# A change to a kernel

A Trainium2 kernel in raw Bass. Each change is traced through the code before it is run; then its result is given, and at the end why.

## The inputs

From the reference program:

~~~python
D_MODEL = 2048
BATCH = 1
SEQ = 512
DEPTH = 1
DEC_BATCH = 1
DEC_SEQ = 32
PAST_LEN = 1024
CHUNK = 64
Q_BLOCK = 128
D_MIX = D_MODEL
ATT_WIDTH = D_MIX // 2
ML_WIDTH = D_MIX - ATT_WIDTH
ATT_HEADS = 8
ATT_DV = ATT_WIDTH // ATT_HEADS
ATT_DQK = ATT_DV // 2
ML_HEADS = 8
ML_DK = ML_WIDTH // ML_HEADS
ML_DV = ML_WIDTH // ML_HEADS
CONV_W = 4
D_FF = 4 * D_MODEL
EPS = 1e-6
N_IN = 3 * ATT_WIDTH + 4 * ML_WIDTH + 2 * ML_HEADS
kernel_name = 'hymba_diffattn_mlstm_stream_step'
_drawn_inputs = setup_inputs
def setup_inputs(seed: int = 0) -> dict:
    key = jax.random.key(seed)
    ks = jax.random.split(key, 24)
    nrm = lambda kk, shape, s: s * jax.random.normal(kk, shape, jnp.float32)
    b_gates = jnp.concatenate([nrm(ks[12], (DEPTH, ML_HEADS), 0.1),
                               3.0 + nrm(ks[13], (DEPTH, ML_HEADS), 0.1)], axis=-1)
    return {
        'x_prompt': nrm(ks[0], (BATCH, SEQ, D_MODEL), 1.0),
        'x_sample': nrm(ks[1], (DEC_BATCH, DEC_SEQ, D_MODEL), 1.0),
        'cache_k': nrm(ks[2], (DEPTH, DEC_BATCH, PAST_LEN, ATT_HEADS, 2 * ATT_DQK), 1.0),
        'cache_v': nrm(ks[3], (DEPTH, DEC_BATCH, PAST_LEN, ATT_HEADS, ATT_DV), 1.0),
        'state_C': nrm(ks[4], (DEPTH, DEC_BATCH, ML_HEADS, ML_DK, ML_DV), 0.1),
        'state_n': nrm(ks[5], (DEPTH, DEC_BATCH, ML_HEADS, ML_DK), 0.1),
        'state_m': nrm(ks[6], (DEPTH, DEC_BATCH, ML_HEADS), 0.5),
        'state_conv': nrm(ks[7], (DEPTH, DEC_BATCH, CONV_W - 1, 2 * ML_WIDTH), 1.0),
        'norm1_w': 1.0 + nrm(ks[8], (DEPTH, D_MODEL), 0.02),
        'w_in': nrm(ks[9], (DEPTH, D_MODEL, N_IN), D_MODEL ** -0.5),
        'conv_w': nrm(ks[10], (DEPTH, CONV_W, 2 * ML_WIDTH), CONV_W ** -0.5),
        'conv_b': nrm(ks[11], (DEPTH, 2 * ML_WIDTH), 0.02),
        'b_gates': b_gates,
        'q_norm_w': 1.0 + nrm(ks[14], (DEPTH, ATT_DQK), 0.02),
        'k_norm_w': 1.0 + nrm(ks[15], (DEPTH, ATT_DQK), 0.02),
        'lambda_qk': nrm(ks[16], (DEPTH, 4, ATT_DQK), 0.1),
        'att_norm_w': 1.0 + nrm(ks[17], (DEPTH, ATT_DV), 0.02),
        'ml_norm_w': 1.0 + nrm(ks[18], (DEPTH, ML_DV), 0.02),
        'w_out': nrm(ks[19], (DEPTH, D_MIX, D_MODEL), D_MIX ** -0.5),
        'norm2_w': 1.0 + nrm(ks[20], (DEPTH, D_MODEL), 0.02),
        'w_up': nrm(ks[21], (DEPTH, D_MODEL, D_FF), D_MODEL ** -0.5),
        'w_down': nrm(ks[22], (DEPTH, D_FF, D_MODEL), D_FF ** -0.5),
    }
def setup_inputs(seed=0):
    import zlib
    import numpy as np
    out = dict(_drawn_inputs(seed))
    spreads = {}
    factors = {'q_norm_w': 5.559,
     'k_norm_w': 3.015,
     'att_norm_w': 5.625,
     'ml_norm_w': 8.0,
     'norm2_w': 3.427}
    for name, (base, spread) in spreads.items():
        noise = np.random.default_rng([zlib.crc32(name.encode()), seed]).standard_normal(out[name].shape)
        drawn = base * np.exp(spread * noise) if base else spread * noise
        out[name] = __import__('jax').numpy.asarray(drawn.astype(out[name].dtype))
    for name, factor in factors.items():
        out[name] = (out[name] * factor).astype(out[name].dtype)
    return out
~~~

## The kernel

This version passes the check below. Parts that the changes do not touch are left out, as marked.

~~~python
from contextlib import ExitStack
import concourse.bass as bass
from concourse import mybir
D_MODEL, SEQ, DEC, PAST = 2048, 512, 32, 1024
HEADS, DK, DQK = 8, 128, 64
D_FF = 4 * D_MODEL
CONV_W = 4
EPS = 1e-6
LAM_INIT = 0.2
P = 128
T = SEQ + DEC
HB = T // 2
KT = D_MODEL // P
NCH = SEQ // P
# ... lines 15 to 32 left out
U_OUT = U_HEAD + ROUNDS
U_END = U_OUT + KT
# ... lines 35 to 40 stand in the diff
SPLIT = [t for h in range(HEADS) for t in (h, HEADS + h)]
OUT_TILE = [8, 9, 10, 0, 1, 2, 3, 4, 5, 6, 11, 12, 13, 14, 15, 7]
# ... lines 43 to 48 left out
HI_PLACE = {t: i for t, i in zip(MIX_LAST + EARLY_TILES, LAST_PLACES[0:2] + tuple(OTHERS[:EARLY]))}
LO_PLACE = {t: i for t, i in zip(MIX_LAST + EARLY_TILES, LAST_PLACES[2:4] + tuple(OTHERS[EARLY:]))}
X2_FIRST = KT - TWICE
OFF = [0, 128, 384, 768]
AW = 1280
SAMPLE_KQ = 256 + P
ATO = {0: 0, 1: 512, 3: 896, 2: 1024}
SB = (PAST + DEC) // 3
BIG = 1e30
LN_MAX = 2.0 ** 63
GR = 40
# ... lines 60 to 67 left out
S_BG = S_MN + 1
S_M0 = S_BG + 1
S_SC = S_M0 + 1
S_LQ = S_SC + 2 * HEADS * PAD
S_ALL = S_LQ + 4 * DQK
ACT_LINKS = 7
N_CONSTS = 24
# ... lines 75 to 81 stand in the diff
PLACE = (0, 1, 3, 4, 5, 2, 6)
STARTS = (True, True, True, True, False, True, False)
FREE_AFTER = (-3, -2, 0, 1, 2, -1, 3)
LO_AT = (2, 3, 4, 5, 6, 0, 1)
# ... lines 86 to 106 left out
    def __init__(self, first, per=0, reg=None):
        self.first, self.per, self.reg = first, per, reg
# ... lines 109 to 124 left out
def build(nc, xT, wstream, wpairs, smalls, kcT, vc, c0, yT, k_out, v_out, st_out, m_out, conv_out):
# ... lines 126 to 128 left out
    with ctx:
# ... lines 130 to 133 left out
        sm = sb("sm", [P, S_ALL])
# ... lines 135 to 149 left out
        with nc.sbuf_tensor("under_forms", [P, F_BYTES // 4], f32):
            with (nc.sbuf_tensor("wa", [P, 4, BW], f32) as wa, nc.sbuf_tensor("ws", [P, 3, BW], f32) as ws,
# ... lines 152 to 167 left out
        psum = ctx.enter_context(nc.psum_tensor("psum", [P, 8, 512], f32))
# ... lines 169 to 176 left out
        pp = psum[:, 4:8, :]
# ... lines 178 to 188 left out
        hid_dram = nc.dram_tensor("hidden_forms", [PAIRS, P, 7, HB], f32, kind="Internal").ap()
# ... lines 190 to 211 left out
        with phase_a:
            def sa(name, shape, dt=f32):
                return phase_a.enter_context(nc.sbuf_tensor(name, shape, dt))
# ... lines 215 to 220 left out
            mk_ident = sa("mk_ident", [P, CW + P])
            mk_T, ident = mk_ident[:, 0:CW], mk_ident[:, CW:CW + P]
            mq_T = sa("mq_T", [P, CW])
            with nc.sbuf_tensor("v_hi", [P, NCH + 1, DK], f32r) as v_hi:
                pass
            v_tok, kw_tok = sa("v_tok", [P, NCH + 1, DK]), sa("kw_tok", [P, NCH + 1, DK])
            v_aug = sa("v_aug", [P, NCH + 1, DK + 1])
            with nc.sbuf_tensor("big_r", [P, 3, AW], f32r) as big_r:
                pass
            big = sa("big", [P, 3, AW])
# ... lines 231 to 235 left out
            low, high = slice(0, 64), slice(64, 128)
            at_hi, at_lo = big_r[:, 2, :], big_r[:, 0, :]
            s_prob = big[0:64, 1, 0:PAST + DEC]
# ... lines 239 to 248 stand in the diff
                pass
            kc_lo = cache_r[:, 0, :]
            vc_hi, vc_lo = (cache_r[:, i, 0:PAST] for i in range(2))
            kc_sb, vc_sb = sa("kc_sb", [P, PAST + DEC]), sa("vc_sb", [P, PAST // P, DK])
            kc_hi = big_r[:, 1, 0:PAST + DEC]
            q_s_hi, q_s_lo = sa("q_s_hi", [P, 2 * DEC], f32r), sa("q_s_lo", [P, 2 * DEC], f32r)
            att_T = mk_T[:, 0:T]
            neg_max, sums, inv = sa("neg_max", [P, 2, NCH]), sa("sums", [P, 2, NCH]), sa("inv", [P, 2, NCH])
            s_max, s_sum, s_inv = sa("s_max", [64, 1]), sa("s_sum", [64, 1]), sa("s_inv", [64, 1])
            blk_r = sa("blk_r", [P, P], f32r)
            stack4 = sa("stack4", [P, DEC])
            causal = sa("causal", [P, P])
            g_col, ws_col = sa("g_col", [P, NCH + 1, HEADS]), sa("ws_col", [P, NCH + 1, HEADS])
            conv_sb = sa("conv_sb", [P, 2 * HEADS, 2, PAD])
# ... lines 263 to 269 stand in the diff
            gates_exp, cols_done, cols_ready = sem("gates_exp"), sem("cols_done"), sem("cols_ready")
# ... lines 271 to 273 left out
            kv_stored, st_stored = sem("kv_stored"), sem("st_stored")
# ... lines 275 to 278 left out
            tok_done, tok_act, decay_sum, decay_ready = (sem("tok_done"), sem("tok_act"),
                                                                  sem("decay_sum"), sem("decay_ready"))
# ... lines 281 to 284 left out
            at_done, at_ready, pt_ready, pv_done = sem("at_done"), sem("at_ready"), sem("pt_ready"), sem("pv_done")
# ... lines 286 to 336 left out
            def _(sp):
# ... lines 338 to 349 left out
                sp.dma_start(sm[:, S_CW:], smalls[:, S_CW:]).then_inc(smalls_loaded, 16)
# ... lines 351 to 433 left out
            def _(pool):
# ... lines 435 to 465 left out
                def dma_after_waits(dst, src, done):
                    pool.wait_ge(smalls_loaded, 16)
                    pool.dma_start(dst, src).then_inc(done, 16)
                def load_head(p, first):
                    if not first:
                        pool.wait_ge(s_y_done, p.v)
                    dma_after_waits(kc_sb[:, 0:PAST], kcT[bass.ds(p.v, 1)].rearrange("a p n -> p (a n)"), cache_loaded)
# ... lines 473 to 477 left out
                    pool.dma_start(vc_sb[:], vc[bass.ds(p.v, 1)].rearrange("a p t n -> p (a t) n")).then_inc(cache_loaded, 16)
                    pool.dma_start(c0_sb[:], c0[bass.ds(p.v, 1)].rearrange("a p n -> p (a n)")).then_inc(c0_loaded, 16)
                    for r, row in enumerate((decay, wi_row, en_row)):
                        pool.dma_start(row[:], rows_dram[r, bass.ds(p.v, 1), :].to_broadcast([P, T])).then_inc(rows_loaded, 16)
                def store_head(p):
                    pool.wait_ge(qk_ready, (p + 1).v)
                    dma_after_waits(k_out[bass.ds(p.v, 1)].rearrange("a p n -> p (a n)"), k_T[:], kv_stored)
                    nc.gpsimd.memset(q_lo[64:128, 0, :].bitcast(f32), 0.0)
                    nc.gpsimd.memset(q_lo[0:64, 1, :].bitcast(f32), 0.0).then_inc(q_lo_cleared, 1)
# ... lines 487 to 493 stand in the diff
                    pool.dma_start(rows_dram[1], gates[6][0:HEADS, :]).then_inc(rows_stored, 16)
                    pool.dma_start(rows_dram[2], tmp[0][0:HEADS, :]).then_inc(rows_stored, 16)
                    pool.dma_start(m_out, m_end[:]).then_inc(stored, 16)
# ... lines 497 to 519 left out
                def load_hidden(t, first=False):
# ... lines 521 to 524 left out
                    src = hid_dram[bass.ds(k.v, 1)].rearrange("a p f t -> p (a f) t")
                    pool.dma_start(hid[:, b, 0:7, :], src).then_inc(hid_loaded[b], 16)
                def hidden_forms(p):
# ... lines 528 to 537 left out
                    nc.gpsimd.tensor_tensor(h[:, 1, :], h[:, 6, :], h[:, 2, :], ALU.add).then_inc(term_ready, 1)
# ... lines 539 to 554 left out
                def add_tile(t, o, n, ready, added):
# ... lines 556 to 560 left out
                    pool.dma_start(yT[:, bass.ds((o * 2 + n).v, 1), :].rearrange("p a t -> p (a t)"),
                                   cbuf[:, n, :, :].rearrange("p b t -> p (b t)"), accum_op=ALU.add).then_inc(added, 16)
# ... lines 563 to 583 left out
            def _(pe):
# ... lines 585 to 611 left out
                def post(p):
# ... lines 613 to 616 left out
                    def to_tokens():
                        pe.wait_ge(silu_ready, (p + 1).v)
                        pe.wait_ge(qk_rstd, (p + 1).v)
                        for n_, (src, at0) in enumerate(((v_T, SEQ), (mk_T, CS), (mv_T, SEQ))):
                            for c in range(NCH):
                                nc.tensor.transpose(pp[:, n_, c * P:(c + 1) * P], src[:, c * P:(c + 1) * P], ident[:])
                            last = nc.tensor.transpose(pp[0:DEC, 3, n_ * P:(n_ + 1) * P], src[:, at0:at0 + DEC], ident[:])
                        last.then_inc(tok_done, 1)
                    def scores(m):
                        def piece():
                            if m == 0:
                                pe.wait_ge(q_lo_cleared, (p + 1).v)
                                pe.wait_ge(qk_lo, (p + 1).v)
                                pe.wait_ge(tok_act, (p + 1).v)
# ... lines 631 to 636 stand in the diff
                                nc.tensor.matmul(pp[:, i, 0:n], q_hi[:, m, i * P:(i + 1) * P], k_split[:, m, 0:n],
                                                 start=True, stop=False, skip_group_check=True)
                                last = nc.tensor.matmul(pp[:, i, 0:n], q_lo[:, m, i * P:(i + 1) * P], k_split[:, m, 0:n],
                                                        start=False, stop=True, skip_group_check=True)
                            last.then_inc(scores_done, 1)
# ... lines 642 to 652 stand in the diff
                                o = ATO[j] + (i - j) * P
# ... lines 654 to 656 left out
                    def values():
                        pe.wait_ge(at_ready, (p + 1).v)
                        pe.wait_ge(pt_ready, (p + 1).v)
                        pe.wait_ge(at_lo_ready, (p + 1).v)
                        for j in range(NCH - 1):
                            keys = slice(ATO[j], ATO[j] + SEQ - j * P)
                            for n_, (v, a) in enumerate(((v_hi, at_hi), (v_hi, at_lo), (v_lo, at_hi))):
                                nc.tensor.matmul(pp[:, 0, j * P:SEQ], v[:, j, :], a[:, keys], start=j == 0 and n_ == 0, stop=False)
# ... lines 665 to 673 stand in the diff
                        pe.wait_ge(att_ready, (p + 1).v)
# ... lines 675 to 679 left out
                                                        start=n_ == 0, stop=n_ == 2)
# ... lines 681 to 691 stand in the diff
                        pe.wait_ge(den_pair_ready, (p + 1).v)
                        sum_rows(ones_r[:], (den_pair,), 2).then_inc(h_done, 1)
                    def sample_transpose():
# ... lines 695 to 699 left out
                        nc.tensor.transpose(pp[0:DEC, 3, 0:64], s_prob[:, PAST:PAST + DEC], ident[0:64, 0:64]).then_inc(s_pt_done, 1)
# ... lines 701 to 709 left out
                    def sample_out():
                        pe.wait_ge(s_pair_ready, (p + 1).v)
                        nc.tensor.matmul(pp[:, 3, 0:DEC], s_pair, stack4[:], start=True, stop=True).then_inc(s_out_done, 1)
# ... lines 713 to 894 left out
            def _(act):
# ... lines 896 to 903 left out
                def rsqrt(out, src, n_, wait_sem, wait_value, done):
                    act.wait_ge(wait_sem, wait_value)
                    nc.scalar.activation(two(out[:]), src, ACT.Ln, scale=1.0 / n_, bias=eps_ap).then_inc(act_self, 1)
                    self_n[0] = self_n[0] + 1
                    act.wait_ge(act_self, self_n[0].v)
                    nc.scalar.activation(out[:], out[:], ACT.Exp, scale=-0.5).then_inc(done, 1)
# ... lines 910 to 925 left out
                act.dma_start(sm[:, 0:S_CW], smalls[:, 0:S_CW]).then_inc(norm_loaded, 16)
# ... lines 927 to 943 left out
                nc.scalar.activation(lam4[:, 2:4], lam4[:, 0:2], ACT.Exp).then_inc(lam_exp, 1)
# ... lines 945 to 947 left out
                def gates_exp_stage():
# ... lines 949 to 952 left out
                    nc.scalar.activation(gates[2][0:HEADS, :], gates[2][0:HEADS, :], ACT.Exp, scale=-1.0).then_inc(act_self, 1)
                    self_n[0] = self_n[0] + 1
                    act.wait_ge(act_self, self_n[0].v)
                    nc.scalar.activation(gates[2][0:HEADS, :], gates[2][0:HEADS, :], ACT.Ln, bias=1.0).then_inc(gates_lf, 1)
# ... lines 957 to 965 stand in the diff
                def post(p):
                    k_self = [0]
                    def own(ins):
                        k_self[0] += 1
                        ins.then_inc(post_self, 1)
                        act.wait_ge(post_self, (p * ACT_LINKS + k_self[0]).v)
                    def inverse(row, given, value, done):
                        act.wait_ge(given, value)
                        own(nc.scalar.activation(row, row, ACT.Ln))
                        nc.scalar.activation(row, row, ACT.Exp, scale=-1.0).then_inc(done, 1)
                    def s0():
# ... lines 977 to 984 left out
                        nc.scalar.activation(tmp[2][:, SEQ:T], mk_T[:, CS:CW], ACT.Exp, scale=-1.0).then_inc(conv_exp, 1)
                        act.wait_ge(conv_ready, (p * 2 + 2).v)
                        nc.scalar.activation(tmp[3][:, 0:SEQ], mq_T[:, 0:SEQ], ACT.Exp, scale=-1.0)
                        nc.scalar.activation(tmp[3][:, SEQ:T], mq_T[:, CS:CW], ACT.Exp, scale=-1.0).then_inc(conv_exp, 1)
# ... lines 989 to 991 left out
                    def s1():
# ... lines 993 to 996 left out
                        nc.scalar.activation(tmp[1][:], tmp[1][:], ACT.Exp, scale=-0.5).then_inc(qk_rstd, 1)
# ... lines 998 to 1003 left out
                    def s2():
# ... lines 1005 to 1007 left out
                        for c in range(NCH):
                            nc.scalar.activation(kw_tok[:, c, :], pp[:, 1, c * P:(c + 1) * P], ACT.Copy,
                                                 scale=ws_col[:, c, bass.ds(p.v, 1)])
                        nc.scalar.activation(v_aug[:, 0:NCH, 0:DK], pp[:, 2, :].rearrange("p (c d) -> p c d", c=NCH), ACT.Copy)
                        nc.scalar.activation(v_tok[0:DEC, NCH, :], pp[0:DEC, 3, 0:P], ACT.Copy)
                        nc.scalar.activation(v_aug[0:DEC, NCH, 0:DK], pp[0:DEC, 3, 2 * P:3 * P], ACT.Copy)
                        nc.scalar.activation(kw_tok[0:DEC, NCH, :], pp[0:DEC, 3, P:2 * P], ACT.Copy,
# ... lines 1015 to 1023 stand in the diff
                        def stage():
# ... lines 1025 to 1027 left out
                            for i in range(NCH):
                                w = (i + 1) * P
                                last = nc.scalar.activation(prob[m][:, OFF[i]:OFF[i] + w], pp[:, i, 0:w], ACT.Exp,
                                                            bias=neg_max[:, m, i:i + 1], accum_out=sums[:, m, i:i + 1])
                            last.then_inc(probs_ready, 1)
                        return stage
                    def s5():
# ... lines 1035 to 1037 left out
                        act.wait_ge(pt_ready, (p + 1).v)
# ... lines 1039 to 1046 left out
                    def s7():
                        act.wait_ge(den_ready, (p + 1).v)
                        nc.scalar.activation(tmp[0][low, :], den[high], ACT.Copy).then_inc(den_half, 1)
# ... lines 1050 to 1055 left out
                    def s8():
# ... lines 1057 to 1062 left out
                        nc.scalar.activation(mo_T[:], mo_T[:], ACT.Exp, scale=-1.0).then_inc(o_exp, 1)
# ... lines 1064 to 1068 left out
                    def s10():
                        act.wait_ge(s_pv_done, (p + 1).v)
                        own(nc.scalar.activation(two(tmp[0][:]), pp[:, 0:2, 0:HB], ACT.Ln, scale=1.0 / DK, bias=eps_ap))
                        nc.scalar.activation(tmp[0][:], tmp[0][:], ACT.Exp, scale=-0.5).then_inc(ml_rstd, 1)
# ... lines 1073 to 1077 left out
                    def s12():
                        act.wait_ge(att_ms_done, (p + 1).v)
                        own(nc.scalar.activation(two(tmp[1][:]), pp[:, 0:2, 0:HB], ACT.Ln, scale=1.0 / DK, bias=eps_ap))
                        nc.scalar.activation(tmp[1][:], tmp[1][:], ACT.Exp, scale=-0.5).then_inc(att_rstd, 1)
# ... lines 1082 to 1094 left out
                def prologue(h):
                    for n_ in range(PER_HEAD):
# ... lines 1097 to 1101 left out
                        if n_ == 5:
# ... lines 1103 to 1106 left out
                            nc.scalar.activation(ws_col[0:DEC, NCH, :], pp[0:DEC, 1, 32:40], ACT.Copy).then_inc(cols_ready, 1)
# ... lines 1108 to 1114 left out
                def scale(j):
# ... lines 1116 to 1123 left out
                def wp_split(p, i):
                    src, done, value = ((wa[:, A11, :], wa_loaded[A11], 16), (ws[:, S_2, :], s2_ready, 1),
# ... lines 1126 to 1135 left out
                    nc.scalar.activation(wp_hi[:, SLOT[i], :], src, ACT.Copy).then_inc(wp_hi_ready, 1)
# ... lines 1137 to 1164 left out
                for r in range(4 * KT):
# ... lines 1166 to 1175 left out
                    if r == FIRST_LOAD:
                        act.wait_ge(stored, 32)
                        act.wait_ge(kv_stored, 32 * HEADS)
                        act.wait_ge(st_stored, 16 * HEADS)
# ... lines 1180 to 1323 left out
            def _(dve):
# ... lines 1325 to 1346 left out
                def x_add(k):
                    dve.wait_ge(x_sq, k + 1)
                    nc.vector.tensor_tensor(acc[:], acc[:], squares[k % 4][:], ALU.add).then_inc(x_acc, 1)
# ... lines 1350 to 1378 left out
                link(nc.vector.scalar_tensor_tensor(out=neg_lam[:], in0=lam4[:, 3:4], scalar=-LAM_INIT, in1=lam4[:, 2:3],
                                                    op0=ALU.add, op1=ALU.subtract))
                link(nc.vector.tensor_copy(lam_sel[32:64, :], neg_lam[32:64, :]))
                def gates_evac():
                    dve.wait_ge(rstd_ready, 1)
                    link(nc.vector.tensor_tensor(gates[0][0:GR, :], gates[0][0:GR, :], rstd[0:GR, :], ALU.mult))
                    nc.vector.tensor_scalar(gates[1][0:HEADS, :], gates[0][32:GR, :], sm[32:GR, S_BG:S_BG + 1], None,
                                            ALU.add).then_inc(gates_raw, 1)
                    link(nc.vector.tensor_scalar(gates[0][0:HEADS, :], gates[0][0:HEADS, :], sm[0:HEADS, S_BG:S_BG + 1], None, ALU.add))
                def gates_scan_stage():
                    z, b, g, M, m = (gates[i][0:HEADS, :] for i in (1, 3, 0, 4, 5))
# ... lines 1390 to 1406 stand in the diff
                        nc.vector.tensor_scalar(nm_end[:, c:c + 1], M[:, hi - 1:hi], -1.0, None, ALU.mult)
                    nc.vector.tensor_copy(m_end[:, 0:1], m[:, SEQ - 1:SEQ])
                    nc.vector.tensor_copy(m_end[:, 1:2], m[:, T - 1:T]).then_inc(gates_scan, 1)
                OUTS = {K_: k_raw, Q_: q_raw, V_: v_T, MV: mv_T, MO: mo_T}
                def evac(h, n_, slot=None):
                    u = h * PER_HEAD + (U_HEAD + n_)
                    src = group(u.mod(2) if slot is None else slot)
# ... lines 1414 to 1420 left out
                    if n_ in OUTS:
                        nc.vector.tensor_tensor(two(OUTS[n_][:]), src, two(rstd[:]), ALU.mult).then_inc(out_taken, 1)
# ... lines 1423 to 1429 left out
                    nc.vector.tensor_tensor(dst[:, CS + PAD:UW], src[:, 1, SEQ - HB:HB], rstd[:, SEQ:T], ALU.mult).then_inc(out_taken, 1)
                def post(p):
                    k_links = [0]
                    def own(ins):
                        k_links[0] += 1
                        ins.then_inc(post_dve, 1)
                        dve.wait_ge(post_dve, (p * DVE_LINKS + k_links[0]).v)
# ... lines 1437 to 1466 left out
                    def silu_one(e, n_):
                        dve.wait_ge(conv_exp, (p * 2 + n_).v)
                        nc.vector.tensor_scalar(e[:], e[:], 1.0, LN_MAX, ALU.add, ALU.min).then_inc(silu_den, 1)
# ... lines 1470 to 1475 left out
                    def s0b():
# ... lines 1477 to 1479 left out
                        silu(tmp[3], mq_T, 1.0, 2).then_inc(silu_ready, 1)
                    def s1():
# ... lines 1482 to 1486 left out
                        nc.vector.scalar_tensor_tensor(out=q_raw[:], in0=q_raw[:], scalar=qn8[:], in1=tmp[1][:],
                                                       op0=ALU.mult, op1=ALU.mult).then_inc(qk_ready, 1)
                        dve.wait_ge(qk_ready, (p + 1).v)
                        nc.vector.tensor_copy(q_s[0:64, 0:DEC], q_raw[0:64, SEQ:T])
                        own(nc.vector.tensor_copy(q_s[64:128, DEC:2 * DEC], q_raw[64:128, SEQ:T]))
                        decay_exponents()
                        dve.wait_ge(qk_hi, (p + 1).v)
                        for m in range(2):
                            h, other = slice(64 * m, 64 * m + 64), slice(64 - 64 * m, 128 - 64 * m)
# ... lines 1496 to 1498 left out
                                                           ALU.subtract)
# ... lines 1500 to 1507 stand in the diff
                        for i in range(NCH):
                            w = (i + 1) * P
                            last = nc.vector.memset(pp[0:64, i, w - 64:w], -BIG)
                        own(last)
# ... lines 1512 to 1521 left out
                    def s4():
                        maxima(1)
                        dve.wait_ge(probs_ready, (p * 2 + 1).v)
                        own(nc.vector.reciprocal(inv[:, 0, :], sums[:, 0, :]))
                        for i in range(NCH):
# ... lines 1527 to 1532 stand in the diff
                        for i in range(NCH):
                            s = slice(OFF[i], OFF[i] + (i + 1) * P)
                            last = nc.vector.scalar_tensor_tensor(out=prob[0][:, s], in0=prob[1][:, s], scalar=inv[:, 1, i:i + 1],
                                                                  in1=prob[0][:, s], op0=ALU.mult, op1=ALU.add)
# ... lines 1537 to 1546 stand in the diff
                        nc.vector.tensor_tensor(at_lo[:, 0:ATO[3]], flat(pp[:, 0:2, :])[:, 0:ATO[3]],
                                                at_hi[:, 0:ATO[3]].bitcast(f32), ALU.subtract).then_inc(at_lo_ready, 1)
# ... lines 1549 to 1551 left out
                    def s6():
                        dve.wait_ge(pv_done, (p + 1).v)
                        dve.wait_ge(c0_loaded, ((p + 1) * 16).v)
# ... lines 1555 to 1577 stand in the diff
                        fold(den, tmp[0][:], den_pair).then_inc(den_pair_ready, 1)
                        dve.wait_ge(s_scores_done, (p + 1).v)
# ... lines 1580 to 1582 left out
                        own(nc.vector.reciprocal(s_inv[:], s_sum[:]))
                        own(nc.vector.tensor_tensor(s_inv[:], s_inv[:], lam_sel[:], ALU.mult))
                        nc.vector.tensor_scalar(s_prob, s_prob, s_inv[:], None, ALU.mult).then_inc(s_probs_ready, 1)
# ... lines 1586 to 1588 left out
                    def s8():
# ... lines 1590 to 1593 left out
                        nc.vector.tensor_tensor(tmp[3][:, SEQ:T], pp[:, 1, P - DEC:P], tmp[2][:, SEQ:T], ALU.mult).then_inc(h_ready, 1)
                        dve.wait_ge(o_exp, (p + 1).v)
                        nc.vector.tensor_scalar(mo_T[:], mo_T[:], 1.0, LN_MAX, ALU.add, ALU.min).then_inc(o_den, 1)
# ... lines 1597 to 1605 left out
                    def s10():
                        dve.wait_ge(s_y_done, (p + 1).v)
                        nc.vector.tensor_reduce(s_pair, pp[:, 2, 0:2 * P].rearrange("p (a n) -> p n a", a=2), axis=AX.X,
                                                op=ALU.add).then_inc(s_pair_ready, 1)
# ... lines 1610 to 1613 left out
                        nc.vector.tensor_tensor(res[:, bass.ds((p + HEADS).v, 1), :].rearrange("p a b -> p (a b)"),
                                                tmp[3][:], mo_T[:], ALU.mult).then_inc(mix_ready, 1)
# ... lines 1616 to 1618 left out
                    def s12():
                        dve.wait_ge(att_rstd, (p + 1).v)
                        nc.vector.scalar_tensor_tensor(out=res[:, bass.ds(p.v, 1), :].rearrange("p a b -> p (a b)"),
                                                       in0=att_T, scalar=an8[:], in1=tmp[1][:],
                                                       op0=ALU.mult, op1=ALU.mult).then_inc(mix_ready, 1)
# ... lines 1624 to 1664 left out
                def wp_lo_part(p, i):
                    dve.wait_ge(wp_hi_ready, split_count(p, i).v)
                    src = (wa[:, A11, :], ws[:, S_2, :], ws[:, S_1, :], ws[:, S_3, :], wa[:, A12, :], wa[:, A22, :],
# ... lines 1668 to 1686 left out
                def sum_1(p):
# ... lines 1688 to 1690 left out
                    nc.vector.tensor_tensor(ws[:, S_1, :], wa[:, A21, :], wa[:, A22, :], ALU.add).then_inc(s1_ready, 1)
                def sum_2(p):
# ... lines 1693 to 1695 left out
                    nc.vector.tensor_tensor(ws[:, S_2, :], wa[:, A11, :], ws[:, S_1, :], ALU.add).then_inc(s2_ready, 1)
                def sum_3(p):
                    reused(p, 3)
                    nc.vector.tensor_tensor(ws[:, S_3, :], wa[:, A11, :], wa[:, A21, :], ALU.add).then_inc(s3_ready, 1)
                def sum_4(p):
                    dve.wait_ge(wp_lo_ready, split_count(p, 1).v)
                    nc.vector.tensor_tensor(ws[:, S_2, :], ws[:, S_2, :], wa[:, A12, :], ALU.add).then_inc(s4_ready, 1)
                head_steps(prologue, both)
                def add_square(j):
# ... lines 1705 to 1709 left out
                    nc.vector.tensor_tensor(acc[:], acc[:], tmp[j % 3][:], ALU.add).then_inc(x_acc, 1)
# ... lines 1711 to 1755 left out
                def plain_c(p, a, b, bank, count, done):
# ... lines 1757 to 1760 left out
                    nc.vector.scalar_tensor_tensor(out=cbuf[:, a, b, :], in0=bank, scalar=0.0, in1=rstd[:, b * HB:(b + 1) * HB],
                                                   op0=ALU.max, op1=ALU.mult).then_inc(done, 1)
# ... lines 1763 to 1768 left out
                nc.vector.tensor_tensor(t2_raw[:], b22, form_lo_raw(2), ALU.add).then_inc(x_term, 1)
# ... lines 1770 to 1797 left out
                def c22(p):
                    dve.wait_ge(u_done, combined(p).v)
                    dve.wait_ge(product_done, (p * 7 + 4).v)
                    nc.vector.tensor_tensor(cbuf[:, 1, 0, :], bank_4, x_first[:], ALU.add).then_inc(v_done, 1)
                    dve.wait_ge(v_done, combined(p).v)
                    nc.vector.tensor_tensor(cbuf[:, 1, 1, :], cbuf[:, 1, 0, :], bank_z, ALU.subtract).then_inc(c22_done, 1)
                def c21(p):
                    dve.wait_ge(c22_done, (p + 1).v)
                    dve.wait_ge(product_done, (p * 7 + 6).v)
                    nc.vector.tensor_tensor(cbuf[:, 1, 0, :], cbuf[:, 1, 0, :], bank_x, ALU.add).then_inc(c21_done, 1)
# ... lines 1808 to 1810 left out
                def relu(p, c, t, src_done):
                    dve.wait_ge(src_done, (p + 1).v)
                    nc.vector.scalar_tensor_tensor(out=c, in0=c, scalar=0.0, in1=rstd[:, t * HB:(t + 1) * HB],
                                                   op0=ALU.max, op1=ALU.mult).then_inc(relu_ready, 1)
                def relu_from(e, b, bank, done):
                    nc.vector.scalar_tensor_tensor(out=e, in0=bank, scalar=0.0, in1=rstd[:, b * HB:(b + 1) * HB],
                                                   op0=ALU.max, op1=ALU.mult).then_inc(done, 1)
# ... lines 1818 to 1853 left out
                def last_up():
# ... lines 1855 to 1880 left out
                    nc.vector.tensor_tensor(cbuf[:, 0, 1, :], bank_z, y_first[:], ALU.add).then_inc(c12_done, 1)
                    dve.wait_ge(product_done, 7 * LAST_UP + 7)
                    nc.vector.tensor_tensor(cbuf[:, 1, 1, :], bank_4, x_first[:], ALU.add).then_inc(c22_done, 1)
# ... lines 1884 to 1890 left out
                def refill(t, part):
                    b, s, f = t.mod(2), t.mod(HALF), (slice(0, 3), slice(3, 5), slice(5, 7))[part]
                    dve.wait_ge(refill_hi, (t * 3 + (part + 1)).v)
                    lo = LO_AT[f.start]
# ... lines 1895 to 1897 left out
                def last_down():
# ... lines 1899 to 1909 left out
                    nc.vector.tensor_tensor(old_22, old_22, x_first[:], ALU.add).then_inc(y_less, 1)
# ... lines 1911 to 1994 left out
    first = np.stack([quarters(gate_w).reshape(-1, P, QW), w_h[0:4]], axis=1).reshape(-1, P, QW)
# ... lines 1996 to 2050 left out
~~~

## The check

Each version is built for the chip and then run in the instruction-level simulator with its race detector on. The run must end, and the outputs must be finite and agree with the reference within bounds. A version can fail by a data race, a semaphore race, a deadlock, NaN or inf, wrong values, a read of memory that it has not written, or a refusal by the build. The simulator fills memory that was never written with NaN and refuses most reads of bytes that still belong to an earlier tile.

## Change 1, to the kernel above

~~~diff
--- before.py
+++ after.py
@@ -35,6 +35,8 @@
 QW = 4 * P
 QUARTERS = 4 * U_END
 PAD = CONV_W - 1
+MW = 2 * P
+NM = SEQ // MW
 UW = T + 2 * PAD
 CW = UW - PAD
 CS = SEQ + PAD
@@ -75,7 +77,7 @@
 BETWEEN = (4, 9, 13)
 GATE_LO = 64
 GATE_SLOT = 3
-DVE_LINKS = 29
+DVE_LINKS = 27
 A11, A12, A21, A22 = range(4)
 S_1, S_2, S_3 = range(3)
 SLOT = (0, 1, 2, 0, 1, 3, 2)
@@ -239,10 +241,12 @@
             s_pt = big_r[:, 2, 0:PAST + P].rearrange("p (j n) -> p j n", j=PAST // P + 1)
             s_pair = big[:, 2, PAST + P:PAST + 2 * P]
             v_new = big_r[:, 0, T:T + 2 * P].rearrange("p (a n) -> p a n", a=2)
-            decay = sa("decay", [P, T])
+            decays = sa("decays", [P, T + NM * P])
+            decay = decays[:, 0:T]
+            decay_2 = decays[:, T:T + NM * P]
             wi_row, en_row = sa("wi_row", [P, T]), sa("en_row", [P, T])
             squares = (tmp[0], tmp[1], decay, wi_row)
-            state = sa("state", [P, NCH + 1, DK + 1])
+            state = sa("state", [P, NM + 1, DK + 1])
             c0_sb = sa("c0_sb", [P, DK + 1])
             den, den_pair = big[:, 0, 0:T], big_r[:, 2, 0:T]
             with nc.sbuf_tensor("cache_r", [P, 2, PAST + DEC], f32r) as cache_r:
@@ -263,7 +267,7 @@
             qn8, an8, lam4, neg_lam, lam_sel = (sa("qn8", [P, 1]), sa("an8", [P, 1]), sa("lam4", [P, 4]),
                                                 sa("neg_lam", [P, 1]), sa("lam_sel", [64, 1]))
             lam_p = kw_tok[:, 0, :].rearrange("p (a d) -> p a d", a=2)
-            m_end, nm_end = sa("m_end", [HEADS, 2]), sa("nm_end", [HEADS, NCH + 1])
+            m_end, nm_end = sa("m_end", [HEADS, 2]), sa("nm_end", [HEADS, NM + 1])
             gates = [flat(big[:, :, :])[0:GR, i * T:(i + 1) * T] for i in range(7)]
             zero_row = tmp[2][0:HEADS, :]
             gates_raw, gates_lf, gates_scan = sem("gates_raw"), sem("gates_lf"), sem("gates_scan")
@@ -487,7 +491,7 @@
                     pool.dma_start(v_out[bass.ds(p.v, 1)].rearrange("a p n -> p (a n)"), v_T[:]).then_inc(kv_stored, 16)
                     pool.wait_ge(state_ready, (p + 1).v)
                     dma_after_waits(st_out[bass.ds(p.v, 1)].rearrange("a s p n -> p (a s) n"),
-                                    state[:, NCH - 1:NCH + 1, :], st_stored)
+                                    state[:, NM - 1:NM + 1, :], st_stored)
                 def prologue(h):
                     pool.wait_ge(gates_exp, 1)
                     pool.dma_start(rows_dram[0], gates[4][0:HEADS, :]).then_inc(rows_stored, 16)
@@ -631,6 +635,8 @@
                                 pe.wait_ge(v_lo_ready, (p + 1).v)
                             else:
                                 pe.wait_ge(probs_ready, (p * 2 + 1).v)
+                                nc.tensor.matmul(pp[:, 0, SAMPLE_KQ - P:SAMPLE_KQ], mk_ident[:, CS:CS + P], mq_T[:, CW - P:CW],
+                                                 start=True, stop=True)
                             for i in range(NCH):
                                 w = (i + 1) * P
                                 n = max(w, 2 * P)
@@ -642,11 +648,12 @@
                         return piece
                     def transpose_weights():
                         pe.wait_ge(probs_ready, (p * 2 + 2).v)
-                        for c in range(NCH):
-                            nc.tensor.matmul(pp[:, 3, c * P:(c + 1) * P], mk_T[:, c * P:(c + 1) * P],
-                                             mq_T[:, c * P:(c + 1) * P], start=True, stop=True)
-                        nc.tensor.matmul(pp[:, 2, SAMPLE_KQ - P:SAMPLE_KQ], mk_ident[:, CS:CS + P], mq_T[:, CW - P:CW],
-                                         start=True, stop=True)
+                        for c in range(NM):
+                            first, second = slice(c * MW, c * MW + P), slice(c * MW + P, (c + 1) * MW)
+                            nc.tensor.matmul(pp[:, 3, c * MW:(c + 1) * MW], mk_T[:, first],
+                                             mq_T[:, c * MW:(c + 1) * MW], start=True, stop=True)
+                            nc.tensor.matmul(pp[:, 2, MW + c * P:MW + (c + 1) * P], mk_T[:, second], mq_T[:, second],
+                                             start=True, stop=True)
                         pe.wait_ge(weights_ready, (p + 1).v)
                         for j in range(NCH):
                             for i in range(j, NCH):
@@ -665,9 +672,9 @@
                         nc.tensor.matmul(pp[:, 0, SEQ - P:SEQ], v_tok[:, NCH - 1, :], at[:, ATO[NCH - 1]:ATO[NCH - 1] + P],
                                          start=False, stop=True)
                         for c in range(NCH):
-                            o = c * (DK + 1) if c < 3 else 512
-                            nc.tensor.matmul(pp[:, 1 + o // 512, o % 512:o % 512 + DK + 1], kw_tok[:, c, :], v_aug[:, c, :],
-                                             start=True, stop=True)
+                            o = c // 2 * (DK + 1)
+                            nc.tensor.matmul(pp[:, 1, o:o + DK + 1], kw_tok[:, c, :], v_aug[:, c, :],
+                                             start=c % 2 == 0, stop=c % 2 == 1)
                         nc.tensor.matmul(pp[:, 2, DK + 1:2 * (DK + 1)], kw_tok[:, NCH, :], v_aug[:, NCH, :],
                                          start=True, stop=True).then_inc(pv_done, 1)
                     def sample_scores():
@@ -681,11 +688,13 @@
                         last.then_inc(s_scores_done, 1)
                     def mlstm():
                         pe.wait_ge(s_exp_ready, (p + 1).v)
-                        for c in range(NCH):
-                            o = pp[:, 0, c * P:(c + 1) * P]
+                        for c in range(NM):
+                            whole = slice(c * MW, (c + 1) * MW)
                             if c:
-                                nc.tensor.matmul(o, state[:, c - 1, 0:DK], mq_T[:, c * P:(c + 1) * P], start=True, stop=False)
-                            nc.tensor.matmul(o, v_aug[:, c, 0:DK], decay[:, c * P:(c + 1) * P], start=(c == 0), stop=True)
+                                nc.tensor.matmul(pp[:, 0, whole], state[:, c - 1, 0:DK], mq_T[:, whole], start=True, stop=False)
+                            nc.tensor.matmul(pp[:, 0, whole], v_aug[:, 2 * c, 0:DK], decay[:, whole], start=(c == 0), stop=False)
+                            nc.tensor.matmul(pp[:, 0, c * MW + P:(c + 1) * MW], v_aug[:, 2 * c + 1, 0:DK],
+                                             decay_2[:, c * P:(c + 1) * P], start=False, stop=True)
                         o = pp[:, 1, 0:P]
                         nc.tensor.matmul(o, c0_sb[:, 0:DK], mq_T[:, CW - P:CW], start=True, stop=False)
                         nc.tensor.matmul(o, v_aug[:, NCH, 0:DK], decay[:, T - P:T], start=False, stop=True)
@@ -957,9 +966,9 @@
                 def gates_weights_stage():
                     act.wait_ge(gates_scan, 1)
                     g, M, m, wi = gates[0], gates[4], gates[5], gates[6]
-                    for c in range(NCH + 1):
-                        lo, hi = c * P, min(T, (c + 1) * P)
-                        prev = 0.0 if c == 0 else (m[0:HEADS, lo - 1:lo] if c < NCH else sm[0:HEADS, S_M0:S_M0 + 1])
+                    for c in range(NM + 1):
+                        lo, hi = c * MW, min(T, (c + 1) * MW)
+                        prev = 0.0 if c == 0 else (m[0:HEADS, lo - 1:lo] if c < NM else sm[0:HEADS, S_M0:S_M0 + 1])
                         nc.scalar.activation(wi[0:HEADS, lo:hi], M[0:HEADS, lo:hi], ACT.Exp, scale=-1.0, bias=prev)
                         nc.scalar.activation(tmp[1][0:HEADS, lo:hi], g[0:HEADS, lo:hi], ACT.Exp, bias=nm_end[:, c:c + 1])
                     nc.scalar.activation(tmp[0][0:HEADS, :], m[0:HEADS, :], ACT.Exp, scale=-1.0).then_inc(gates_exp, 1)
@@ -1015,9 +1024,12 @@
                                              scale=ws_col[0:DEC, NCH, bass.ds(p.v, 1)]).then_inc(tok_act, 1)
                     def decay_exps():
                         act.wait_ge(decay_sum, (p + 1).v)
-                        for c in range(NCH):
-                            nc.scalar.activation(decay[:, c * P:(c + 1) * P], decay[:, c * P:(c + 1) * P], ACT.Exp,
-                                                 scale=-1.0, bias=g_col[:, c, bass.ds(p.v, 1)])
+                        for c in range(NM):
+                            whole, second = slice(c * MW, (c + 1) * MW), slice(c * P, (c + 1) * P)
+                            nc.scalar.activation(decay[:, whole], decay[:, whole], ACT.Exp,
+                                                 scale=-1.0, bias=g_col[:, 2 * c, bass.ds(p.v, 1)])
+                            nc.scalar.activation(decay_2[:, second], decay_2[:, second], ACT.Exp,
+                                                 scale=-1.0, bias=g_col[:, 2 * c + 1, bass.ds(p.v, 1)])
                         nc.scalar.activation(decay[0:DEC, SEQ:T], decay[0:DEC, SEQ:T], ACT.Exp, scale=-1.0,
                                              bias=g_col[0:DEC, NCH, bass.ds(p.v, 1)]).then_inc(decay_ready, 1)
                     def soft(m):
@@ -1390,17 +1402,17 @@
                     dve.wait_ge(gates_lf, 1)
                     link(nc.vector.scalar_tensor_tensor(out=z, in0=z, scalar=0.0, in1=gates[2][0:HEADS, :],
                                                         op0=ALU.min, op1=ALU.subtract))
-                    for c in range(NCH + 1):
-                        lo, hi = c * P, min(T, (c + 1) * P)
+                    for c in range(NM + 1):
+                        lo, hi = c * MW, min(T, (c + 1) * MW)
                         last = nc.vector.tensor_tensor_scan(out=b[:, lo:hi], data0=z[:, lo:hi], data1=zero_row[:, lo:hi],
                                                             initial=0.0, op0=ALU.add, op1=ALU.add)
                     link(last)
                 def gates_max_stage():
                     z, b, g, M, m = (gates[i][0:HEADS, :] for i in (1, 3, 0, 4, 5))
                     link(nc.vector.tensor_tensor(g, g, b, ALU.subtract))
-                    for c in range(NCH + 1):
-                        lo, hi = c * P, min(T, (c + 1) * P)
-                        prev = 0.0 if c == 0 else (m[:, lo - 1:lo] if c < NCH else sm[0:HEADS, S_M0:S_M0 + 1])
+                    for c in range(NM + 1):
+                        lo, hi = c * MW, min(T, (c + 1) * MW)
+                        prev = 0.0 if c == 0 else (m[:, lo - 1:lo] if c < NM else sm[0:HEADS, S_M0:S_M0 + 1])
                         link(nc.vector.tensor_tensor_scan(out=M[:, lo:hi], data0=g[:, lo:hi], data1=g[:, lo:hi],
                                                           initial=prev, op0=ALU.max, op1=ALU.max))
                         link(nc.vector.tensor_tensor(m[:, lo:hi], b[:, lo:hi], M[:, lo:hi], ALU.add))
@@ -1500,8 +1512,10 @@
                         last.then_inc(qk_lo, 1)
                     def decay_exponents():
                         dve.wait_ge(rows_loaded, ((p + 1) * 48).v)
-                        for c in range(NCH):
-                            nc.vector.tensor_tensor(decay[:, c * P:(c + 1) * P], decay[:, c * P:(c + 1) * P], causal[:], ALU.add)
+                        for c in range(NM):
+                            first, second = slice(c * MW, c * MW + P), slice(c * MW + P, (c + 1) * MW)
+                            nc.vector.tensor_tensor(decay[:, first], decay[:, first], causal[:], ALU.add)
+                            nc.vector.tensor_tensor(decay_2[:, c * P:(c + 1) * P], decay[:, second], causal[:], ALU.add)
                         nc.vector.tensor_tensor(decay[:, SEQ:T], decay[:, SEQ:T], causal[:, 0:DEC], ALU.add).then_inc(decay_sum, 1)
                     def maxima(m):
                         dve.wait_ge(scores_done, (p * 2 + (m + 1)).v)
@@ -1527,6 +1541,9 @@
                             s = slice(OFF[i], OFF[i] + (i + 1) * P)
                             last = nc.vector.tensor_scalar(prob[0][:, s], prob[0][:, s], inv[:, 0, i:i + 1], None, ALU.mult)
                         own(last)
+                        dve.wait_ge(decay_ready, (p + 1).v)
+                        nc.vector.tensor_tensor(decay[0:DEC, SEQ:T], pp[0:DEC, 0, SAMPLE_KQ - DEC:SAMPLE_KQ], decay[0:DEC, SEQ:T],
+                                                ALU.mult)
                         dve.wait_ge(probs_ready, (p * 2 + 2).v)
                         own(nc.vector.reciprocal(inv[:, 1, :], sums[:, 1, :]))
                         own(nc.vector.tensor_scalar(inv[:, 1, :], inv[:, 1, :], neg_lam[:], None, ALU.mult))
@@ -1537,10 +1554,8 @@
                         last.then_inc(weights_ready, 1)
                     def s5():
                         dve.wait_ge(at_done, (p + 1).v)
-                        dve.wait_ge(decay_ready, (p + 1).v)
                         nc.vector.tensor_tensor(decay[:, 0:SEQ], pp[:, 3, :], decay[:, 0:SEQ], ALU.mult)
-                        nc.vector.tensor_tensor(decay[0:DEC, SEQ:T], pp[0:DEC, 2, SAMPLE_KQ - DEC:SAMPLE_KQ], decay[0:DEC, SEQ:T],
-                                                ALU.mult).then_inc(pt_ready, 1)
+                        nc.vector.tensor_tensor(decay_2, pp[:, 2, MW:MW + NM * P], decay_2, ALU.mult).then_inc(pt_ready, 1)
                         dve.wait_ge(at_hi_ready, (p + 1).v)
                         nc.vector.tensor_tensor(at_lo[:, ATO[2]:AW], pp[:, 2, 0:AW - ATO[2]], at_hi[:, ATO[2]:AW].bitcast(f32),
                                                 ALU.subtract)
@@ -1555,23 +1570,27 @@
                         if not (p.reg is None and p.first == 0):
                             dve.wait_ge(st_stored, (p * 16).v)
                         own(nc.vector.tensor_copy(state[:, 0, :], pp[:, 1, 0:DK + 1]))
-                        for c in range(1, NCH):
-                            src = pp[:, 1, c * (DK + 1):(c + 1) * (DK + 1)] if c < 3 else pp[:, 2, 0:DK + 1]
-                            own(nc.vector.scalar_tensor_tensor(out=state[:, c, :], in0=state[:, c - 1, :],
-                                                               scalar=wi_row[:, (c + 1) * P - 1:(c + 1) * P], in1=src,
-                                                               op0=ALU.mult, op1=ALU.add))
-                        nc.vector.scalar_tensor_tensor(out=state[:, NCH, :], in0=c0_sb[:], scalar=wi_row[:, T - 1:T],
+                        for c in range(1, NM):
+                            nc.vector.scalar_tensor_tensor(out=state[:, c, :], in0=state[:, c - 1, :],
+                                                           scalar=wi_row[:, (c + 1) * MW - 1:(c + 1) * MW],
+                                                           in1=pp[:, 1, c * (DK + 1):(c + 1) * (DK + 1)],
+                                                           op0=ALU.mult, op1=ALU.add)
+                        nc.vector.scalar_tensor_tensor(out=state[:, NM, :], in0=c0_sb[:], scalar=wi_row[:, T - 1:T],
                                                        in1=pp[:, 2, DK + 1:2 * (DK + 1)], op0=ALU.mult, op1=ALU.add)
-                        nc.vector.tensor_tensor(mq_T[:, P:SEQ], mq_T[:, P:SEQ], wi_row[:, P:SEQ], ALU.mult)
+                        nc.vector.tensor_tensor(mq_T[:, MW:SEQ], mq_T[:, MW:SEQ], wi_row[:, MW:SEQ], ALU.mult)
                         nc.vector.tensor_tensor(mq_T[:, CS:CW], mq_T[:, CS:CW], wi_row[:, SEQ:T], ALU.mult).then_inc(state_ready, 1)
                         dve.wait_ge(state_ready, (p + 1).v)
                         own(nc.vector.tensor_scalar(den[:, SEQ:T], mq_T[:, CS:CW], c0_sb[:, DK:DK + 1], None, ALU.mult))
                         nc.vector.tensor_tensor(den[0:DEC, SEQ:T], den[0:DEC, SEQ:T], decay[0:DEC, SEQ:T], ALU.add)
                         nc.vector.tensor_copy(den[:, 0:P], decay[:, 0:P])
-                        for c in range(1, NCH):
-                            s = slice(c * P, (c + 1) * P)
-                            last = nc.vector.scalar_tensor_tensor(out=den[:, s], in0=mq_T[:, s], scalar=state[:, c - 1, DK:DK + 1],
-                                                                  in1=decay[:, s], op0=ALU.mult, op1=ALU.add)
+                        for c in range(1, NM):
+                            s = slice(c * MW, (c + 1) * MW)
+                            own(nc.vector.scalar_tensor_tensor(out=den[:, s], in0=mq_T[:, s], scalar=state[:, c - 1, DK:DK + 1],
+                                                               in1=decay[:, s], op0=ALU.mult, op1=ALU.add))
+                        nc.vector.tensor_tensor(den[:, P:MW], decay[:, P:MW], decay_2[:, 0:P], ALU.add)
+                        for c in range(1, NM):
+                            s = slice(c * MW + P, (c + 1) * MW)
+                            last = nc.vector.tensor_tensor(den[:, s], den[:, s], decay_2[:, c * P:(c + 1) * P], ALU.add)
                         last.then_inc(den_ready, 1)
                     def s7():
                         dve.wait_ge(den_half, (p + 1).v)
~~~

### Trace

1. The hunks, in order.
- Constants: `MW = 256`, `NM = 2`; `DVE_LINKS` goes from 29 to 27.
- Buffers: `decays` [P, 800] is split into `decay` (0:544) and `decay_2` (544:800). `state` becomes [P, 3, 129] and `nm_end` [8, 3].
- Pool: stores `state[:, 1:3]`.
- PE `scores(1)`: the sample key-query product now goes to bank 0, columns 256:384.
- PE `transpose_weights`: key-query products go to bank 3 (two of 256 columns) and bank 2 columns 256:512.
- PE `values`: four key-value products go to bank 1 as two pairs.
- PE `mlstm`: 256-wide outputs in bank 0, with `decay_2`.
- ACT: gate weights per 256 tokens; `decay_exps` also covers `decay_2`.
- DVE: gate scans per 256, `decay_exponents`, a sample multiply in `s4`, the `decay_2` multiply in `s5`, and the state and denominator in `s6`.

2. Link count. The old `s6` wrapped c=1,2,3 of the state recurrence in `own`, three links. The new recurrence has c=1 only, unwrapped. The denominator adds one `own`, at c=1. The net is −3+1 = −2, and 29−2 = 27. The other edited blocks add no `own`. The count agrees.

3. Space. `decays` adds 256·4 = 1024 bytes per partition. `state` drops 2·129·4 = 1032 bytes. Growth is nil.

4. Gates. c=0 covers 0:256, c=1 256:512, c=2 512:544. `prev` is 0.0, then `m[:, 255:256]`, then `S_M0`. The m write at c=0 is linked before the scan at c=1 reads it. `nm_end` receives three columns from M at 255, 511 and 543. ACT reads the same three after `gates_scan`. `wi` uses the same bounds, so each 256 chunk is one recurrence step.

5. Decay. For c=0, `decay[:, 0:128]` gets `causal`, and `decay_2[:, 0:128]` is `decay[:, 128:256]` plus `causal`. `decay[:, 128:256]` stays unmasked, which is right: keys 0..127 all precede queries 128..255. ACT uses `g_col[:, 0]` for the wide piece and `g_col[:, 1]` for `decay_2`; for c=1 it uses `g_col[:, 2]` and `g_col[:, 3]`. Every byte of `decay_2` is written before ACT reads it, behind `decay_sum`. For key ≤ query the exponent g−M is at most 0, so no overflow arises.

6. Could `decay_2` be rewritten by the next head while PE still reads it in `mlstm`? DVE waits `rows_loaded` for (p+1)·48. The row loads follow Pool's `pool.wait_ge(s_y_done, p.v)` in `load_head`, as `decay` itself requires. The PE stage giving `s_y_done` is in left-out lines; `decay` rests on it in the same way, and it comes with the sample stages after `mlstm` by the printed definitions.

7. PSUM writes in `transpose_weights`. They follow `probs_ready` for (p*2+2), so soft(1) has left all banks. Bank 3 takes 0:256 and 256:512; bank 2 takes 256:384 and 384:512. The later transposes use bank 2 columns 0:256 (`AW - ATO[2]` = 256). A new start clears written bits of the bank, not data, by the Trainium skill's PSUM page, so finished products survive.

8. `s5`. `decay[:, 0:SEQ]` multiplies with bank 3 and `decay_2` with bank 2, 256:512. `decay_ready` was already waited in `s4` on the same engine. `pt_ready` now comes from the bank 2 read, and ACT's `act.wait_ge(pt_ready, ...)` still follows it. VectorE has one PSUM input in each.

9. `values`. c=0 starts at o=0 and c=1 adds; c=2 starts at o=129 and c=3 adds. The second start clears bits of the bank when the first pair is complete, so no partial sum is lost. Bank 2 129:258 holds the sample. `s6` reads bank 1 0:129 and 129:258, and bank 2 129:258, after `pv_done`.

10. `s6`. `state[:, 0]` is owned before c=1 reads it. `state[:, 1]` is read next by Pool, after `state_ready`, which a later DVE instruction raises. The scalar is `wi_row[:, 511:512]`. Query scaling is 256:512. Denominator: 0:128 copy; 256:512 owned; 128:256 is `decay` plus `decay_2[:, 0:128]`; 384:512 adds `decay_2[:, 128:256]` to a finished value. `den_ready` rides the last. All four key blocks are counted once.

11. `mlstm`. c=0: start over 0:256, then add into 128:256. c=1: start with `state[:, 0]` over 256:512, add `v_aug[:, 2]`, then add `v_aug[:, 3]` into 384:512. The start at c=1 clears bits only after chunk 0 is complete. A stop over part of the started range also occurs in `values` for bank 0, where start covers 0:512 and stop 384:512, so its form is known to build.

12. The sample product in `scores(1)`. It is issued after `probs_ready` for (p*2+1), so soft(0) has finished bank 0. The score matmul for i=0 writes 0:256 only, so 256:384 survives. Its operands were covered by `silu_ready` in `to_tokens`. `SAMPLE_KQ` = 384, so DVE reads 352:384 after `scores_done` in `maxima(1)`. PE's next write to bank 0 in transposes comes after `weights_ready`, later on DVE.

13. Does that DVE read meet ACT in bank 0? soft(1) reads `pp[:, 0, 0:128]`, while DVE reads `pp[0:DEC, 0, 352:384]` before its wait for `probs_ready` (p*2+2). The Trainium skill's PSUM page counts two reads in one bank and quadrant as a collision. What orders them in print is only `decay_ready`, and where `decay_exps` is called relative to soft(1) lies in left-out lines. If it follows soft(1), the read is ordered. If it precedes, ACT reads bank 0 first in its four passes, while DVE does a reciprocal and four multiplies, 1280 columns, before the read. Overlap in time is then unlikely, but a strict order is missing. No bytes are shared and neither side writes.

14. Can the earlier `decay_ready` wait deadlock? `decay_exps` needs only `decay_sum` from `s1`. The old `s5` wait forces it before ACT's `pt_ready` wait. Only a place behind `at_done` would close a cycle, and no printed line puts it there.

15. Weighing. Arithmetic, counts, accumulation groups and reuse all close. The riskiest new access is the `s4` read of bank 0 beside soft(1); it shares no bytes with ACT, and `decay_ready` is the one line that may order it. The forecast leans to a pass, with a bank conflict as the main alternative.

Verdict before the run: it passes the check (chance of passing: 62 in 100).

### Result

The version failed with a data race.

~~~text
PsumBankConflict: PSUM bank conflict (core 0): DVE READ(psum) and the earlier Activation READ(psum) both use PSUM bank 4, partitions 0-31, and nothing orders them: the earlier instruction is Activation instruction #137 and engine DVE is only synchronized with Activation instructions through #136.
Prior Instruction I-11424 : ACT Activation wait:S[max_ready]>=2 out=[dt.float32@big_set+1280:[[3840, 128], [1, 128]], dt.float32@sums_set+4:[[8, 128], [1, 1]]] in=[dt.float32@psum_set+2048:[[4096, 128], [1, 128]], dt.float32@neg_max_set+4:[[8, 128], [1, 1]], 1, 0] func=ActivationFunctionType.Exp 
Current Instruction I-14649 : DVE TensorTensor wait:S[decay_ready]>=1 out=[dt.float32@decays_set+512:[[800, 32], [1, 32]]] in=[dt.float32@psum_set+2400:[[4096, 32], [1, 32]], dt.float32@decays_set+512:[[800, 32], [1, 32]]] op=AluOpType.mult 
~~~

## Trying a fix

Step 13 found it: the DVE TensorTensor reads offset 2400, bank 4, beside Activation #137, the first soft(1) Exp at offset 2048. `decay_ready` reaches only #136. The repair is to put the read after soft(1), whose last Exp raises `probs_ready` to p*2+2.

~~~diff
--- before.py
+++ after.py
@@ -1543,7 +1543,7 @@
                         own(last)
                         dve.wait_ge(decay_ready, (p + 1).v)
+                        dve.wait_ge(probs_ready, (p * 2 + 2).v)
                         nc.vector.tensor_tensor(decay[0:DEC, SEQ:T], pp[0:DEC, 0, SAMPLE_KQ - DEC:SAMPLE_KQ], decay[0:DEC, SEQ:T],
                                                 ALU.mult)
-                        dve.wait_ge(probs_ready, (p * 2 + 2).v)
                         own(nc.vector.reciprocal(inv[:, 1, :], sums[:, 1, :]))
                         own(nc.vector.tensor_scalar(inv[:, 1, :], inv[:, 1, :], neg_lam[:], None, ALU.mult))
~~~

After `probs_ready` reaches p*2+2, soft(1) has finished its PSUM reads. PE then writes only banks 2 and 3 of `pp` until `weights_ready`, which a later DVE instruction raises, so the moved read meets nobody in bank 0 and its product is still there. No link, buffer or wait is added. The remaining risk is a fault the first one hid, most likely around the partly stopped groups in `mlstm` or the reads in `s5`. Chance of passing: 86 in 100.

The patched version passed the check.

The run confirms that the read behind `probs_ready` at p*2+2 passes the check; the patched version was not run on a chip. It cures the fault and adds no wait. It gives up only the sample read beside `soft(1)`; the early product in `scores(1)` stays. The forecast's claim that the read "meets nobody in bank 0" rests, for the Activation engine, on left-out lines, and the run found no conflict there. Its sentence that `decay_ready` reaches only #136 says more than the message does: the message gives #136 as the last Activation instruction that DVE is synchronized with, and left-out lines decide which wait that comes from.

## Why change 1 failed

The rule is the message's and the PSUM page of the Trainium skill's: two engines that access one bank and quadrant at the same time collide, reads included, whatever the columns, and the check asks that something orders them.

Before the change the product lay in bank 2 and `s5` read it after `at_done`. The line that raises `at_done` is left out; if it follows the weight transposes, as the names say, PE reaches it only past its own wait for `probs_ready, (p * 2 + 2).v`, so both softmax stages were over.

The chip does not arbitrate, and by that page colliding readers mostly get wrong data. Whether the two meet in time in the failing version was not run on a chip, but nothing prevents it.

The trace in hindsight. Step 13 named the exact pair and the rule, then let it go with "Overlap in time is then unlikely, but a strict order is missing. No bytes are shared and neither side writes." The check asks for an order and not a likely gap in time, and the page cited in that step counts reads of disjoint columns as a collision. So neither the unlikely overlap nor the unshared bytes excuses the missing order that the step itself names, and step 15 repeated the point that no bytes are shared. The estimate of the overlap also leaves out a late Activation engine: if `decay_exps` is called directly before `soft(1)`, a DVE that is held at `decay_ready` is released just as the first Exp of `soft(1)` comes up, whatever DVE did before.

The branch that would have saved the read was `decay_exps` after `soft(1)`. The message rules it out, since DVE had waited for `decay_ready` and was still not synchronized with #137, the first Exp of `soft(1)`. The print already spoke against it: `decay_exps` is defined between `s2` and `soft`, and the change puts the multiply ahead of `dve.wait_ge(probs_ready, (p * 2 + 2).v)`, which gains little if `decay_ready` already comes after `soft(1)`. The patched version needs neither branch, since it keeps the `decay_ready` wait and reads only after the wait that covers `soft(1)`.

To carry over. When a PSUM read is moved ahead of a wait, check for each other engine that uses the same bank and quadrant that some remaining wait orders the two, even if both only read and their columns differ; a gap in expected timing is not an order.
